# A change to a kernel

A Trainium2 kernel in raw Bass. Each change is traced through the code before it is run; then its result is given, and at the end why.

## The inputs

From the reference program:

~~~python
D_MODEL = 1024
BATCH = 1
SEQ = 512
DEPTH = 2
EXPAND = 2
D_MIX = EXPAND * D_MODEL
D_CONV = D_MIX // 2
D_RET = D_MIX - D_CONV
CONV_GROUPS = 8
CONV_K = 3
RET_HEADS = 8
RET_HEAD_DIM = D_RET // RET_HEADS
CHUNK = 128
ROPE_BASE = 10000.0
NORM_EPS = 1e-6
IN_COLS = 4 * D_CONV + 4 * D_RET
N_META = 16
EPS = 1e-6
SSD_D_INNER = 2 * D_MODEL
SSD_HEAD_DIM = 64
SSD_HEADS = SSD_D_INNER // SSD_HEAD_DIM
SSD_GROUPS = 8
SSD_HPG = SSD_HEADS // SSD_GROUPS
SSD_STATE = 128
SSD_CONV = 4
SSD_CHUNK = 128
SSD_CONV_DIM = SSD_D_INNER + 2 * SSD_GROUPS * SSD_STATE
SSD_IN_DIM = SSD_D_INNER + SSD_CONV_DIM + SSD_HEADS
MLA_HEADS = 16
MLA_NOPE = 64
MLA_ROPE = 32
MLA_V = 64
MLA_QK = MLA_NOPE + MLA_ROPE
MLA_Q_RANK = 384
MLA_KV_RANK = 256
MLA_IN_DIM = MLA_Q_RANK + MLA_KV_RANK + MLA_ROPE
ROPE_THETA = 10000.0
ATTN_BLOCK = 128
D_FF = 4 * D_MODEL
N_SSD_LAYERS = (DEPTH + 1) // 2
N_MLA_LAYERS = DEPTH // 2
_drawn_inputs = setup_inputs
def setup_inputs(seed=0):
    out = dict(first_inputs(seed))
    for name, value in second_inputs(seed + 1).items():
        if name != "x":
            out[name + "_2"] = value
    return out
def setup_inputs(seed=0):
    import zlib
    import numpy as np
    out = dict(_drawn_inputs(seed))
    spreads = {}
    factors = {'ln_mix_2': 3.541,
     'ln_mlp_2': 3.41,
     'ssd_conv_b_2': 3.505,
     'ssd_norm_2': 5.149,
     'mla_q_a_norm_2': 8.0,
     'mla_kv_a_norm_2': 8.0,
     'mla_q_norm_2': 8.0,
     'mla_k_norm_2': 8.0,
     'ssd_d_2': 4.262}
    for name, (base, spread) in spreads.items():
        noise = np.random.default_rng([zlib.crc32(name.encode()), seed]).standard_normal(out[name].shape)
        drawn = base * np.exp(spread * noise) if base else spread * noise
        out[name] = __import__('jax').numpy.asarray(drawn.astype(out[name].dtype))
    for name, factor in factors.items():
        out[name] = (out[name] * factor).astype(out[name].dtype)
    return out
~~~

## The kernel

This version passes the check below. Parts that the changes do not touch are left out, as marked.

~~~python
import numpy as np
import concourse.bass as bass
from concourse import mybir
from concourse.alu_op_type import AluOpType as ALU
F32 = mybir.dt.float32
F32R = mybir.dt.float32r
BF16 = mybir.dt.bfloat16
I32 = mybir.dt.int32
ACT = mybir.ActivationFunctionType
AX_X = mybir.AxisListType.X
AX_XY = mybir.AxisListType.XY
P = 128
D = 1024
KT = D // P
SEQ = 512
NOPE, ROPE = 64, 32
QK = NOPE + ROPE
META = 16
L = META + SEQ
HALF = L // 2
# ... lines 21 to 28 left out
MLP = QUARTERS * 2 * KT
U_DT = LAYERS1 * LAYER1
U_SSD = U_DT + 1
U_SSD_OUT = U_SSD + GROUPS * GROUP
U_MLP0 = U_SSD_OUT + 2 * KT
U_MLA = U_MLP0 + MLP
U_MLA_V = U_MLA + 6
U_PAIR = U_MLA_V + 2
PAIRS = 8
U_MLA_OUT = U_PAIR + PAIRS
U_MLP1 = U_MLA_OUT + KT
UNITS = U_MLP1 + MLP
# ... lines 41 to 45 left out
    at = 0
# ... lines 47 to 70 left out
SIGNALS = (
    "load0", "load1", "ones_in", "const", "pos", "cols", "x0", "x1", "x2", "x3", "meta", "decay", "table", "stored",
    "w_hi", "w_lo", "unit",
    "sq", "sq_sum", "ssq", "norm_total", "mean", "mean_ln", "rinv0", "newton", "h_hi", "h_lo",
    "scaled_table",
    "ang", "reduce", "angle", "trig", "signed", "u_pad",
    "conv_x", "conv_b", "conv_r", "tap", "conv_y", "c", "cz_in", "cz", "rz_in", "rz", "v_t", "v_turned", "v", "q_part", "q_read",
    "q_rot", "k_part", "k_read", "k_rot", "scores", "decayed", "ret", "ret_sq", "ret_total", "ret_y",
    "mix_y", "mix_hi", "mix",
    "o", "o_sq", "ossq", "post_total", "post_o", "resid",
    "add", "relu", "relu_sq", "hidden_hi", "hidden",
    "dt_scaled", "dt_a", "dt_v", "dt_turned", "dt_end", "lifted", "z_in", "z2",
    "tap2", "conv2", "silu", "b_turned", "bt2", "cb_sum", "cb", "x_turned", "xdt", "states_sum",
    "state", "a_row", "decay1", "masked", "decay2", "c_dec", "weighted", "y_part", "skip", "gated", "y_sq",
# ... lines 85 to 91 stand in the diff
NC = L // Q
HG = 4
HC = 64 * HG
STATES = NC - 1
STEPS_OF_STATE = 2 * STATES - 1
U_KV, U_KPE, U_Q = U_MLA, U_MLA + 2, U_MLA + 3
U_V = (U_MLA + 6, U_MLA + 8)
U_PAIRS = [U_MLA + 7] + [U_MLA + 8 + pair for pair in range(1, PAIRS)]
LOADED = list(range(UNITS))
LOADED[U_KPE:U_Q + 3] = [U_MLA + 5, U_MLA + 2, U_MLA + 3, U_MLA + 4]
LOADED[U_MLA + 7:U_MLA + 9] = [U_PAIR, U_MLA_V + 1]
QT = SEQ // P
KEYS = [META + P * (t + 1) for t in range(QT)]
# ... lines 105 to 108 left out
FREED = (("pt", -2), ("exp2", -2), ("exp2", -1), ("exp2", -1)) * 2
QK_HALF = HALF + 2
QK_WIDE = 4 * QK_HALF
def halves(t):
    return t.rearrange("p (a c) -> p a c", a=2)
class Memory:
    def __init__(self, nc, ins, out):
        self.nc, self.ins, self.out = nc, ins, out
        self.S = {name: nc.alloc_semaphore("s_" + name) for name in SIGNALS}
        self.top = -(-nc.sbuf_base // 32) * 32
        self.resid = self.sbuf("resid", [P, KT, L])
        base = self.top
        self.h_hi = self.sbuf("h_hi", [P, KT, L], F32R)
        h_lo_at = self.top
        self.h_lo = self.sbuf("h_lo", [P, KT, L], F32R)
        mix_hi_at = self.top
        self.mix_hi = self.sbuf("mix_hi", [P, 2 * KT, L], F32R)
        mix_lo_at = self.top
# ... lines 127 to 129 left out
        self.w_lo = self.sbuf("w_lo", [P, 4, 8 * P], F32R)
        self.cols = self.sbuf("cols", [P, N_COLS])
        self.ident = self.sbuf("ident", [P, P])
        self.ones = self.sbuf("ones", [P, P])
# ... lines 134 to 138 left out
        self.square = self.sbuf("square", [P, 2, L])
# ... lines 140 to 143 left out
        self.psum = nc.alloc_psum_tensor("psum", [P, 8, 512], F32)
        self.scale = self.sbuf("scale", [P, L])
        shared = self.top
# ... lines 147 to 150 left out
        o_at = self.top
# ... lines 152 to 156 left out
        assert self.top >= o_at + 4 * KT * SEQ
# ... lines 158 to 160 left out
        self.top = shared
        self.xs = self.sbuf("xs", [P, 2 * KT, L], at=mix_lo_at)
        self.zs = self.sbuf("zs", [P, 2 * KT, L], at=mix_hi_at)
        self.xdte = self.sbuf("xdte", [P, STATES, HC], at=self.top)
        self.part = self.sbuf("part", [P, 2, L])
        self.cdec = self.sbuf("cdec", [P, 2, L - Q])
        self.flat_xdt = self.sbuf("flat_xdt", [P, NC * HC], at=self.top)
        self.xdt = self.sbuf("xdt", [P, NC, HC])
        self.state = self.sbuf("state", [P, STATES, HC])
        self.btt = self.sbuf("btt", [P, STATES, P])
        self.cbd = self.sbuf("cbd", [P, L])
        self.bt, self.ct = self.sbuf("bt", [P, L]), self.sbuf("ct", [P, 2, L])
        self.y2 = self.sbuf("y2", [P, 2, L])
        self.lift = self.sbuf("lift", [P, 2, 3 + L])
        self.rows = self.sbuf("rows", [P, L], BF16)
        self.dt_tok, self.neg_a = self.sbuf("dt_tok", [P, NC, 32]), self.sbuf("neg_a", [P, NC, 32])
        self.dte, self.fall = self.sbuf("dte", [P, NC, 32]), self.sbuf("fall", [P, NC, 32])
        self.a = self.sbuf("a", [P, 1])
        self.top = shared
        self.v_all = self.sbuf("v_all", [P, QT + 1, 2 * PAIRS * 64], at=base)
        at = base + 4 * (QT + 1) * 2 * PAIRS * 64
        self.mean2 = self.sbuf("mean2", [P, QK_WIDE], at=at)
        self.newton2 = self.sbuf("newton2", [P, QK_WIDE], at=at + 4 * QK_WIDE)
        rinv2 = self.sbuf("rinv2_0", [P, QK_WIDE], at=at + 8 * QK_WIDE)
        assert at + 12 * QK_WIDE <= h_lo_at + 4 * KT * L
        self.rinv2 = (rinv2, self.sbuf("rinv2_1", [P, QK_WIDE]))
        self.lat = self.sbuf("lat", [P, 5, L], at=self.top)
        self.q2, self.k2 = self.sbuf("q2", [P, 2, 2, SEQ]), self.sbuf("k2", [P, 2, 2, L])
        self.p = self.sbuf("p", [P, 2, L])
        self.kpe, self.ksq = self.sbuf("kpe", [P, L]), self.sbuf("ksq", [P, L])
        self.kpe_part = self.sbuf("kpe_part", [P, 2, QK_HALF])
# ... lines 192 to 197 stand in the diff
        size = int(np.prod(shape[1:])) * (2 if dt == BF16 else 4)
        start = self.top if at is None else at
        if at is None:
            self.top += -(-size // 32) * 32
        return self.nc.alloc_sbuf_tensor_at("sb_" + name, shape, dt, offset=start)
    def col(self, name, i=0, rows=slice(0, P)):
        return self.cols[rows, COLS[name] + i:COLS[name] + i + 1]
    def both(self, bank):
        return self.psum[:, bank:bank + 2, 0:HALF]
    def flat(self, at, n):
        return self.psum[:, :, :].rearrange("p b c -> p (b c)")[:, at:at + n]
    def group_out(self, grp, c):
        return (self.y2, self.scaled)[grp % 2][:, c, :]
    def q_scale(self, pair, h, t):
        at = QK_HALF * (2 * h + t // 2) + HALF + t % 2
        return self.rinv2[pair % 2][:, at:at + 1]
# ... lines 214 to 219 left out
def span(n):
    return (META, (SEQ,)) if n in (0, 1, 5) else (0, (HALF, HALF))
def columns(n):
    return slice(span(n)[0], L)
def loaded(u):
    if U_SSD_OUT <= u < U_MLP0:
        m, half = OUT_UNITS[u - U_SSD_OUT]
# ... lines 227 to 231 left out
def sync_program(g, e):
    S = g.S
    for u in range(UNITS):
        if u >= 2:
            e.wait_ge(S["w_lo"], u - 1)
        e.dma_start(g.w_raw[:, u % 2, :], g.ins["weights"][loaded(u)]).then_inc(S[f"load{u % 2}"], 16)
        if u == 1:
            for i in range(4):
                sync_x(g, e, i)
            for to, name in ((g.ident, "ident"), (g.ident16, "ident16"), (g.mask_t, "mask_t"),
                             (g.mask, "mask"), (g.sel, "sel")):
                e.dma_start(to[:, :], g.ins[name]).then_inc(S["const"], 16)
    for m in range(KT):
        e.wait_ge(S["add"], ADD_MLP1 + (QUARTERS - 1) * KT + m + 1)
        e.dma_start(g.out[:, m, :], g.resid[:, m, META:L]).then_inc(S["stored"], 16)
    e.wait_ge(S["stored"], 16 * KT)
def pool_low(g, e, first, last):
    S = g.S
    for u in range(first, last):
        e.wait_ge(S["w_hi"], u + 1)
# ... lines 252 to 258 stand in the diff
    for i, tile, at, first, last in plan or [(i, i, bank, i == 0, i == 7) for i in range(8)]:
        for n, (w, xs) in enumerate(((g.w_hi, x_hi), (g.w_hi, x_lo), (g.w_lo, x_hi))):
            c = c0
            for b, wd in enumerate(width):
                mm = e.matmul(g.psum[0:m, at + b, 0:wd], w[:, slot, P * i:P * i + m],
                              xs[:, tile, c:c + wd], start=first and n == 0, stop=last and n == 2)
                c += wd
    return mm
def pe_norm_sum(g, e, n, m):
    S = g.S
    c, widths = span(n)
    e.wait_ge(S["sq"], n * KT + m + 1)
    for b, w in enumerate(widths):
        mm = e.matmul(g.psum[:, 6 + b, 0:w], g.ones[:, :], g.square[:, m % 2, c:c + w],
# ... lines 273 to 275 left out
def pe_units_behind_norm(g, e, n, units, banks, sums=False):
    S = g.S
    c0, widths = span(n)
    e.wait_ge(S["w_lo"], units[-1] + 1)
    for i in range(KT):
        e.wait_ge(S["h_lo"], n * KT + i + 1)
        for u, bank in zip(units, banks):
            mm = pe_unit(g, e, u, bank, (g.h_hi, g.h_lo), c0, widths,
                         [(i, i, bank, i == 0, i == KT - 1)])
# ... lines 285 to 288 left out
def pe_norm(g, e, n):
    S = g.S
# ... lines 291 to 293 left out
    for b, w in enumerate(widths):
        e.matmul(g.psum[:, 6 + b, 0:w], g.ones[:, :], g.ssq[:, c:c + w], start=True, stop=False)
        mm = e.matmul(g.psum[:, 6 + b, 0:w], g.ones[:, :], g.square[:, 1, c:c + w], start=False,
# ... lines 297 to 299 left out
def pe_head(g, e, l, f):
    S = g.S
# ... lines 302 to 311 left out
    else:
        e.wait_ge(S["w_lo"], u + 1)
        pe_unit(g, e, u, 0, x, META, (SEQ,)).then_inc(S["unit"], 1)
        e.wait_ge(S["conv_b"], t)
        e.wait_ge(S["w_lo"], u + 2)
        pe_unit(g, e, u + 1, 1, x, META, (SEQ,)).then_inc(S["unit"], 1)
        e.wait_ge(S["cz_in"], t)
    e.wait_ge(S["w_lo"], u + 3)
# ... lines 320 to 322 left out
    e.wait_ge(S["w_lo"], u + 4)
# ... lines 324 to 328 left out
    for j in range(SEQ // P):
        mm = e.transpose(g.psum[:, 7, P * j:P * j + P], g.v_t[:, P * j:P * j + P], g.ident[:, :])
    mm.then_inc(S["v_turned"], 1)
    e.wait_ge(S["q_read"], t + 1)
    e.wait_ge(S["w_lo"], u + 5)
    pe_unit(g, e, u + 4, 0, x, META, (SEQ,)).then_inc(S["unit"], 1)
    e.wait_ge(S["k_rot"], t + 1)
    for j in range(SEQ // P):
        if j == 2:
            e.wait_ge(S["k_read"], t + 1)
            e.wait_ge(S["w_lo"], u + 6)
# ... lines 340 to 344 left out
    e.wait_ge(S["w_lo"], u + 7)
# ... lines 346 to 351 left out
        mm = e.matmul(g.psum[:, 6, P * j:SEQ], g.v[:, j, :], g.s[:, OFF1[j]:OFF1[j] + WIDE1[j]],
                      start=j == 0, stop=j == 3)
    mm.then_inc(S["ret"], 1)
    e.wait_ge(S["c"], t + 1)
    e.wait_ge(S["w_lo"], u + 8)
    pe_unit(g, e, u + 7, 3, x, META, (SEQ,)).then_inc(S["unit"], 1)
    e.wait_ge(S["ret_sq"], t + 1)
    e.matmul(g.psum[:, 7, :], g.ones[:, :], g.square[:, 0, 0:SEQ], start=True,
             stop=True).then_inc(S["ret_total"], 1)
def pe_out1(g, e, l):
    S = g.S
    for m in range(KT):
# ... lines 364 to 369 left out
        e.wait_ge(S["w_lo"], u + 1)
        pe_unit(g, e, u, j, x, META, (SEQ,),
                [(n, n, j, n == 0, False) for n in range(8)]).then_inc(S["unit"], 1)
        e.wait_ge(S["w_lo"], u + 2)
# ... lines 374 to 377 left out
def pe_post(g, e, l):
    S = g.S
    e.wait_ge(S["ossq"], (l + 1) * KT - 1)
    e.matmul(g.psum[:, 6, :], g.ones[:, :], g.ssq[:, 0:SEQ], start=True, stop=False)
    e.wait_ge(S["o_sq"], (l + 1) * KT)
    e.matmul(g.psum[:, 6, :], g.ones[:, :], g.square[:, 1, 0:SEQ], start=False,
# ... lines 384 to 386 left out
def pe_dt_turn(g, e):
    S = g.S
    e.wait_ge(S["dt_v"], DT_ROWS)
    for j in range(NC):
        e.transpose(g.psum[0:Q, 6, 32 * j:32 * j + 32], g.square[0:32, 0, Q * j:Q * j + Q],
                    g.ident[0:32, 0:32])
    for j in range(NC):
        mm = e.transpose(g.psum[0:Q, 7, 32 * j:32 * j + 32], g.y2[0:32, 1, Q * j:Q * j + Q],
                         g.ident[0:32, 0:32])
    mm.then_inc(S["dt_turned"], 1)
def pe_dt_end(g, e):
    S = g.S
    e.wait_ge(S["dt_v"], DT_TOKENS)
    e.matmul(g.psum[:, 6, 0:32 * NC], g.ident[0:Q, Q - 1:Q].to_broadcast([Q, P]),
             g.neg_a[0:Q, :, :], start=True, stop=True).then_inc(S["dt_end"], 1)
def pe_ssd_unit(g, e, grp, i, blocks=range(KT)):
    S = g.S
    u = U_SSD + GROUP * grp + i
    bank = (0, 2, 0, 2, 0, 0)[i]
    if blocks[0] == 0:
# ... lines 407 to 416 left out
        e.wait_ge(S["w_lo"], u + 1)
    mm = pe_unit(g, e, u, bank, (g.h_hi, g.h_lo), plan=[(k, k, bank, k == 0, k == 7) for k in blocks])
    if blocks[-1] == KT - 1:
        mm.then_inc(S["unit"], 1)
def pe_ssd_b_turn(g, e, grp):
    S = g.S
# ... lines 423 to 428 left out
    for j in range(STATES):
        mm = e.transpose(g.flat(6 * 512 + 128 + P * j, P)[0:Q], g.bt[:, Q * j:Q * j + Q],
                         g.ident[:, :])
    mm.then_inc(S["b_turned"], 1)
def pe_ssd_cb(g, e, grp):
    S = g.S
    e.wait_ge(S["silu"], 4 * grp + 2)
    e.wait_ge(S["lifted"], 4 * grp + 4)
    for j in range(NC):
        at = slice(Q * j, Q * j + Q)
        mm = e.matmul(g.flat(2 * 512 + 248 + Q * j, Q)[0:Q], g.bt[:, at], g.ct[:, grp % 2, at],
                      start=True, stop=True)
    mm.then_inc(S["cb_sum"], 1)
def pe_ssd_x_turn(g, e, grp, c):
    S = g.S
# ... lines 444 to 452 left out
    for j in range(NC):
        mm = e.transpose(g.flat((4, 2)[c] * 512 + 128 + P * j, P)[0:Q],
                         g.xs[:, 2 * grp + c, Q * j:Q * j + Q], g.ident[:, :])
    mm.then_inc(S["x_turned"], 1)
def pe_ssd_states(g, e, grp):
    S = g.S
# ... lines 459 to 461 left out
        mm = e.matmul(g.flat(2 * 512 + HC * j, HC), g.btt[0:Q, j, :], g.xdte[0:Q, j, :], start=True,
                      stop=True)
    mm.then_inc(S["states_sum"], 1)
def pe_ssd_a(g, e, grp, h):
    S = g.S
# ... lines 467 to 471 left out
    for half in range(2):
        mm = e.matmul(g.flat(6 * 512 + 248 + HALF * half, HALF), g.sel[0:96, n:n + 1].to_broadcast([96, P]),
                      g.rows[0:96, HALF * half:HALF * half + HALF], start=True, stop=True)
    mm.then_inc(S["a_row"], 1)
def pe_ssd_mask(g, e, grp, h):
    S = g.S
    n = HG * grp + h
    e.wait_ge(S["decay1"], n + 1)
    for half in range(2):
        e.matmul(g.flat(6 * 512 + 248 + HALF * half, HALF)[0:Q], g.sel[0:96, n:n + 1].to_broadcast([96, Q]),
                 g.rows[0:96, HALF * half:HALF * half + HALF], start=True, stop=False)
        mm = e.matmul(g.flat(6 * 512 + 248 + HALF * half, HALF)[0:Q], g.ident16[0:Q, 0:Q],
# ... lines 484 to 487 left out
    S = g.S
# ... lines 489 to 497 left out
        mm = e.matmul(out, g.xdt[0:Q, j, 64 * h:64 * h + 64], g.part[0:Q, h % 2, Q * j:Q * j + Q],
                      start=True, stop=j == 0)
# ... lines 500 to 503 left out
def pe_ssd_total(g, e, grp, bank):
    S = g.S
    e.wait_ge(S["y_sq"], 2 * grp + 2)
    for c in range(2):
        for half in range(2):
            mm = e.matmul(g.psum[:, bank + half, 0:HALF], g.ones[:, :],
                          g.square[:, c, HALF * half:HALF * half + HALF], start=c == 0, stop=c == 1)
# ... lines 511 to 525 left out
OUT_UNITS = [(0, 0), (1, 0), (0, 1), (1, 1), (2, 0), (3, 0), (2, 1), (3, 1)]
OUT_UNITS += [(m, half) for m in range(4, KT) for half in range(2)]
OUT_BANKS = (0, 2, 4, 6, 0, 2, 4, 2)
def ssd_out_done(m):
    return U_SSD_OUT + OUT_UNITS.index((m, 1)) + 1
def pe_ssd_out(g, e, m, half, tiles=range(KT)):
    S = g.S
    u, bank = U_SSD_OUT + OUT_UNITS.index((m, half)), OUT_BANKS[m]
    if tiles[0] == 0:
        e.wait_ge(S["w_lo"], u + 1)
# ... lines 536 to 546 left out
    for k in tiles:
        e.wait_ge(S["mix2"], KT * half + k + 1)
        mm = pe_unit(g, e, u, bank, (g.mix_hi, g.mix_lo),
                     plan=[(k, KT * half + k, bank, half == 0 and k == 0, half == 1 and k == KT - 1)])
    return mm
def pe_ssd(g, e):
    S = g.S
# ... lines 554 to 591 left out
    for m, half in OUT_UNITS[8:]:
# ... lines 593 to 596 left out
    S = g.S
# ... lines 598 to 603 left out
def pe_mlp(g, e, which):
    S = g.S
# ... lines 606 to 610 left out
    for qi in range(QUARTERS):
        q = QUARTERS * which + qi
        for m in range(2 if qi == 0 else 0, KT):
            n = 2 * KT * qi + m
            pe_mlp_bank_free(g, e, which, n)
            e.wait_ge(S["w_lo"], units + n + 1)
            pe_unit(g, e, units + n, mlp_bank(n), (g.h_hi, g.h_lo), c0,
                    widths).then_inc(S["unit"], 1)
        for m in range(KT):
            n = 2 * KT * qi + KT + m
            bank = mlp_bank(n)
            pe_mlp_bank_free(g, e, which, n)
            e.wait_ge(S["w_lo"], units + n + 1)
            for k in range(KT):
                if m == 0:
                    e.wait_ge(S["hidden"], q * KT + k + 1)
                mm = pe_unit(g, e, units + n, bank, (g.mix_hi, g.mix_lo), c0, widths,
                             [(k, k, bank, k == 0, k == 7)])
            mm.then_inc(S["unit"], 1)
def pe_latent(g, e):
    S = g.S
# ... lines 632 to 635 left out
    e.wait_ge(S["w_lo"], U_KPE + 1)
    pe_unit(g, e, U_KPE, 4, h).then_inc(S["unit"], 1)
    def q_unit(c):
        e.wait_ge(S["lat"], 1 + c // 2)
        e.wait_ge(S["w_lo"], U_Q + c + 1)
        pe_unit(g, e, U_Q + c, c, h, META, (SEQ,)).then_inc(S["unit"], 1)
    def q_total(c):
        e.wait_ge(S["lat_sq"], 3 + c)
        e.matmul(g.psum[:, 3, :], g.ones[:, :], g.square[:, c % 2, 0:SEQ], start=c == 0,
# ... lines 645 to 647 left out
    for c in range(2):
        e.wait_ge(S["lat_sq"], c + 1)
        for half in range(2):
            mm = e.matmul(g.psum[:, 6 + half, 0:HALF], g.ones[:, :],
                          g.square[:, c, HALF * half:HALF * half + HALF], start=c == 0, stop=c == 1)
# ... lines 653 to 655 left out
    for half in range(2):
        mm = e.matmul(g.psum[:, 4 + half, 0:HALF], g.ones[64:96, :],
                      g.ksq[64:96, HALF * half:HALF * half + HALF], start=True, stop=True)
# ... lines 659 to 663 left out
def pe_v(g, e, half):
    S = g.S
# ... lines 666 to 669 left out
    e.wait_ge(S["w_lo"], u + 1)
    for i in range(QT + 1):
        w, at = (P, META + P * i) if i < QT else (META, 0)
        bank = 4 + (5 * half + i) % 4
        if 5 * half + i >= 4:
            e.wait_ge(S["v2"], 5 * half + i - 3)
        for t in range(2):
            for n, (x, ws) in enumerate(((g.mix_hi, g.w_hi), (g.mix_lo, g.w_hi),
                                         (g.mix_hi, g.w_lo))):
                mm = e.matmul(g.psum[0:w, bank, :], x[:, 3 + t, at:at + w],
                              ws[:, u % 4, 512 * t:512 * t + 512], start=t == 0 and n == 0,
                              stop=t == 1 and n == 2)
        mm.then_inc(S["v2_sum" if i < QT else "unit"], 1)
PAIR_BLOCKS = tuple((3 * h + n, n, h, n == 0, n == 2) for h in range(2) for n in range(3))
PAIR_BLOCKS += ((6, 3, 2, True, False), (7, 4, 2, False, True))
def pe_pair_block(g, e, pair, i):
    S = g.S
    u = U_PAIRS[pair]
    if i == 0:
        e.wait_ge(S["lat_lo"], 5)
        e.wait_ge(S["w_lo"], u + 1)
        if pair:
            e.wait_ge(S["q_squared"], pair)
            e.wait_ge(S["turn"], 2 * pair + 2)
    if i == 3 and pair >= 3:
        e.wait_ge(S["mix3"], pair - 2)
    if i == 6 and pair:
        e.wait_ge(S["mean"], rs_qk(pair - 1, 1))
    c0, widths = (META, (SEQ,)) if i < 6 else (0, (HALF, HALF))
    mm = pe_unit(g, e, u, 0, (g.mix_hi, g.mix_lo), c0, widths, [PAIR_BLOCKS[i]])
    if i == 5:
        mm.then_inc(S["q_proj"], 1)
    if i == 7:
        mm.then_inc(S["unit"], 1)
def pe_pair_totals(g, e, pair, h, half):
    S = g.S
    if half == 0:
        if h == 0:
            e.wait_ge(S["q_squared"], pair + 1)
# ... lines 709 to 722 stand in the diff
    S = g.S
    pair, n = divmod(i, NS)
    h, t, at = STEPS[n]
    if n % 4 == 0:
        e.wait_ge(S["k_done"], 2 * pair + h + 1)
    if i == 0:
        e.wait_ge(S["v2"], 2 * (QT + 1))
# ... lines 730 to 736 stand in the diff
    else:
        e.matmul(g.flat(at, KEYS[t]), q, k[:, 0:KEYS[t]], start=True, stop=False)
    e.matmul(g.flat(at + KEYS[t] - P, P), g.ident16[:, :], g.mask[:, :], start=False,
             stop=True).then_inc(S["scores2"], 1)
def pe_turn_p(g, e, i):
    S = g.S
    h, t, _ = STEPS[i % NS]
    e.wait_ge(S["exp2"], i + 1)
    if i:
        e.wait_ge(S["pt"], i)
    else:
        e.wait_ge(S["v2"], 2 * (QT + 1))
# ... lines 749 to 756 stand in the diff
    h, t, _ = STEPS[n]
    head = 2 * pair + h
    e.wait_ge(S["pt"], i + 1)
    if head and n % 4 == 0:
        e.wait_ge(S["out2"], head)
    pt = g.pt[:, i % 2, :]
    dst = g.psum[:, 7, 256 * h + 64 * t:256 * h + 64 * t + 64]
# ... lines 764 to 770 stand in the diff
    e.wait_ge(S["out2"], 2 * pair + 2)
    if pair + 2 < PAIRS:
        e.wait_ge(S["turn"], 2 * (pair + 2) + 4)
    if pair:
        e.wait_ge(S["mix3"], pair)
    for t in range(QT):
        mm = e.transpose(g.psum[:, 1, P * t:P * t + P], g.out2[:, pair % 2, t, :], g.ident[:, :])
    mm.then_inc(S["out_turned"], 1)
MLA_BANKS = (0, 2, 3, 4, 5, 0, 2, 3)
FILLERS = [(m, n) for m in range(3) for n in range(PAIRS - 2)] + [(m, PAIRS - 2) for m in range(3)]
PLACES = [(NS * (PAIRS - 2) + n, at) for n, at in ((2, 0), (3, 0), (4, 0), (5, 0), (6, 0), (7, 0), (7, 1))]
PLACES += [(NS * (PAIRS - 1) + n, at) for n in range(NS) for at in range(2) if (n, at) not in ((0, 0), (4, 1))]
FILL = dict(zip(PLACES, FILLERS))
assert len(PLACES) == len(FILLERS)
def pe_mla_out(g, e, m, tiles):
    S = g.S
    u, bank = U_MLA_OUT + m, MLA_BANKS[m]
    if tiles[0] == 0:
        e.wait_ge(S["w_lo"], u + 1)
        if m == 0:
            e.wait_ge(S["q_squared"], PAIRS)
            e.wait_ge(S["turn"], 2 * PAIRS + 2)
        elif m < 3:
            e.wait_ge(S["mean"], rs_qk(PAIRS - 1, 1))
        elif m < 5:
            e.wait_ge(S["exp2"], ALL_STEPS)
        else:
            e.wait_ge(S["add"], ADD_MLA + m - 4)
    for n in tiles:
        if m < 3:
            e.wait_ge(S["mix3"], n + 1)
        mm = pe_unit(g, e, u, bank, (g.mix_hi, g.mix_lo), META, (SEQ,),
                     [(n, KT + n, bank, n == 0, n == 7)])
# ... lines 804 to 812 left out
        for half in range(2):
# ... lines 814 to 817 left out
        pair, n = divmod(i, NS)
# ... lines 819 to 860 left out
    S = g.S
# ... lines 862 to 866 left out
    S = g.S
# ... lines 868 to 871 left out
def act_norm_tile(g, e, n, m):
    S = g.S
# ... lines 874 to 881 left out
    e.activation(g.square[:, m % 2, c], g.resid[:, m, c], ACT.Square).then_inc(S["sq"], 1)
# ... lines 883 to 887 left out
    S = g.S
# ... lines 889 to 891 left out
def act_head(g, e, l, f):
    S = g.S
    t = l * HEADS1 + f
    u = l * LAYER1 + f * ITER1
    T = slice(META, L)
# ... lines 897 to 915 left out
    e.activation(g.square[:, 0, 0:SEQ], g.psum[:, 6, :], ACT.Square).then_inc(S["ret_sq"], 1)
# ... lines 917 to 921 left out
def act_out1(g, e, l):
    S = g.S
    for m in range(KT):
# ... lines 925 to 933 left out
        e.activation(g.square[:, j, 0:SEQ], g.psum[:, j, :], ACT.Square).then_inc(S["o_sq"], 1)
def act_post(g, e, l):
    S = g.S
# ... lines 937 to 947 left out
    S = g.S
# ... lines 949 to 956 left out
    S = g.S
# ... lines 958 to 964 left out
    S = g.S
# ... lines 966 to 975 left out
def act_ssd_squares(g, e, grp):
    S = g.S
    for c in range(2):
        e.wait_ge(S["gated"], 2 * grp + c + 1)
        e.activation(g.square[:, c, :], g.group_out(grp, c), ACT.Square).then_inc(S["y_sq"], 1)
def act_ssd_setup(g, e, grp):
    S = g.S
# ... lines 983 to 989 left out
    S = g.S
# ... lines 991 to 994 left out
    at = 6 * 512 + 248
# ... lines 996 to 1008 left out
    S = g.S
# ... lines 1010 to 1013 left out
    S = g.S
# ... lines 1015 to 1048 left out
def act_mlp(g, e, which):
    S = g.S
# ... lines 1051 to 1053 left out
    for qi in range(QUARTERS):
        q = QUARTERS * which + qi
        for m in range(KT):
# ... lines 1057 to 1061 left out
            e.activation(g.scaled[:, m % 2, c], g.square[:, m % 2, c],
                         ACT.Square).then_inc(S["relu_sq"], 1)
            e.activation(g.mix_hi[:, m, c], g.square[:, m % 2, c],
                         ACT.Square).then_inc(S["hidden_hi"], 1)
        for m in range(KT):
            u = units + 2 * KT * qi + KT + m
            if u + LEAD < UNITS:
                act_split(g, e, u + LEAD)
            act_add(g, e, count + qi * KT, m, 4 if which == 0 and qi == QUARTERS - 1 else None)
def act_latent(g, e):
    S = g.S
    e.dma_start(g.table[:, :], g.ins["rope_table"]).then_inc(S["table"], 16)
    act_norm(g, e, 4)
    for c in range(2):
        act_split(g, e, U_KV + c + LEAD)
        e.wait_ge(S["lat"], c + 1)
        e.activation(g.square[:, c, :], g.lat[:, c, :], ACT.Square).then_inc(S["lat_sq"], 1)
    act_split(g, e, U_KPE + LEAD)
    e.wait_ge(S["kpe_in"], 1)
    e.activation(g.ksq[64:96, :], g.p[64:96, 0, :], ACT.Square).then_inc(S["kpe_sq"], 1)
# ... lines 1082 to 1085 left out
    for c in range(3):
        act_split(g, e, U_Q + c + LEAD)
        e.wait_ge(S["lat"], 3 + c)
        e.wait_ge(S["lat_total"], max(1, c))
        e.activation(g.square[:, c % 2, 0:SEQ], g.lat[:, 2 + c, 0:SEQ],
                     ACT.Square).then_inc(S["lat_sq"], 1)
    act_rsqrt(g, e, rs_latent(1), g.mean[:, 0:SEQ], g.rinv[:, 0:SEQ])
    for c in range(3):
        e.wait_ge(S["lat_scaled"], 3 + c)
        e.activation(g.mix_hi[:, c, META:L], g.scaled[:, c % 2, 0:SEQ],
                     ACT.Copy).then_inc(S["lat_hi"], 1)
def act_v(g, e, half):
    S = g.S
    act_split(g, e, U_V[half] + LEAD)
    for i in range(QT + 1):
        w = P if i < QT else META
        if i < QT:
# ... lines 1103 to 1108 stand in the diff
    S = g.S
# ... lines 1110 to 1116 stand in the diff
    e.wait_ge(S["unit"], U_PAIRS[pair] + 1)
    if pair == 0:
        e.wait_ge(S["kpe_total"], 1)
    else:
        e.wait_ge(S["qk_total"], 2 * pair)
    e.activation(halves(g.ksq[:, :]), g.both(2), ACT.Square).then_inc(S["k_squared"], 1)
    if pair >= 2:
        e.wait_ge(S["scores2"], NS * (pair - 1))
    for h in range(2):
        rows = slice(64 * h, 64 * h + 64)
        e.activation(halves(g.k2[0:64, pair % 2, h, :]), g.both(2)[rows], ACT.Copy,
                     scale=g.col("k_norm", 1, rows)).then_inc(S["k_raw"], 1)
def act_pair_rsqrt(g, e, pair, h):
    act_rsqrt(g, e, rs_qk(pair, h), g.norms(g.mean2, h), g.norms(g.rinv2[pair % 2], h))
def act_exp(g, e, i):
    S = g.S
    pair, n = divmod(i, NS)
    h, t, at = STEPS[n]
    e.wait_ge(S["top"], i + 1)
    if i >= 2:
        e.wait_ge(S["p_turned"], i - 1)
    c = 4 * h + t
    e.activation(g.p[:, i % 2, 0:KEYS[t]], g.flat(at, KEYS[t]), ACT.Exp, bias=g.neg_top[:, n:n + 1],
                 scale=g.q_scale(pair, h, t),
                 accum_out=g.total[:, pair % 2, c:c + 1]).then_inc(S["exp2"], 1)
def act_copy_pt(g, e, i):
    S = g.S
    t = STEPS[i % NS][1]
    e.wait_ge(S["p_turned"], i + 1)
    if i >= 2:
# ... lines 1147 to 1153 stand in the diff
    S = g.S
    e.wait_ge(S["out_turned"], pair + 1)
    e.activation(g.mix_hi[:, KT + pair, META:L], g.psum[:, 1, :], ACT.Copy).then_inc(S["mix3_hi"], 1)
def act_mla(g, e):
    act_latent(g, e)
    act_v(g, e, 0)
    act_pair_q_squares(g, e, 0)
    act_pair_keys(g, e, 0)
    act_split(g, e, U_PAIRS[0] + LEAD)
    act_v(g, e, 1)
    act_split(g, e, U_PAIRS[1] + LEAD)
    for h in range(2):
        act_pair_rsqrt(g, e, 0, h)
    act_pair_q_squares(g, e, 1)
    for i in range(ALL_STEPS):
        pair, n = divmod(i, NS)
# ... lines 1170 to 1194 left out
def scalar_program(g, e):
    S = g.S
    e.dma_start(g.cols[:, :], g.ins["cols"]).then_inc(S["cols"], 16)
    e.dma_start(g.ones[:, :], g.ins["ones"]).then_inc(S["ones_in"], 16)
# ... lines 1199 to 1227 left out
    S = g.S
# ... lines 1229 to 1237 left out
    S = g.S
# ... lines 1239 to 1244 left out
    S = g.S
# ... lines 1246 to 1254 left out
    S = g.S
# ... lines 1256 to 1260 left out
    S = g.S
# ... lines 1262 to 1265 left out
    S = g.S
# ... lines 1267 to 1272 left out
def dve_turns(g, e, n, turn):
    S = g.S
    s, whole = 7 * n, g.k
    e.tensor_scalar(whole[:, :], g.q[:, :], 1 / (2 * np.pi), turn, ALU.mult,
# ... lines 1277 to 1282 left out
def dve_reduced(g, e, n, turn, table):
    S = g.S
# ... lines 1285 to 1294 left out
    e.tensor_scalar(red, red, 2 * np.pi * turn, PI_BELOW, ALU.add,
# ... lines 1296 to 1299 left out
    S = g.S
# ... lines 1301 to 1306 left out
def dve_rotate(g, e, bank, out, part, read, final, t):
    S = g.S
    half = P // 2
    e.tensor_tensor(g.rot[0:half, 0, :], g.psum[half:P, bank, :], g.sin_r[half:P, :],
                    ALU.mult).then_inc(S[part], 1)
    e.wait_ge(S[part], 2 * t + 1)
    e.tensor_tensor(g.rot[half:P, 0, :], g.psum[0:half, bank, :], g.sin_r[0:half, :],
                    ALU.mult).then_inc(S[part], 1)
    e.wait_ge(S[part], 2 * t + 2)
    e.tensor_tensor(g.rot[:, 1, :], g.psum[:, bank, :], g.cos_r[:, :],
# ... lines 1317 to 1321 left out
    S = g.S
# ... lines 1323 to 1327 left out
def dve_head(g, e, l, f):
    S = g.S
    t = l * HEADS1 + f
    u = l * LAYER1 + f * ITER1
    T = slice(META, L)
# ... lines 1333 to 1362 left out
    def decayed(j):
        at = slice(OFF1[j], OFF1[j] + WIDE1[j])
# ... lines 1365 to 1397 left out
def dve_out1(g, e, l):
    S = g.S
    for m in range(KT - 1):
        e.wait_ge(S["o_sq"], l * KT + m + 1)
        e.wait_ge(S["ossq"], l * KT + m) if l * KT + m else None
        e.tensor_tensor(g.ssq[:, 0:SEQ], g.ssq[:, 0:SEQ], g.square[:, m % 2, 0:SEQ],
                        ALU.add).then_inc(S["ossq"], 1)
def dve_post(g, e, l):
    S = g.S
    T = slice(META, L)
# ... lines 1408 to 1432 left out
def dve_dt(g, e):
    S = g.S
    v, dt, ex = g.cbd[:, :], g.square[:, 0, :], g.part[:, 1, :]
# ... lines 1436 to 1463 left out
def dve_dt_rows(g, e):
    S = g.S
    v, dt, rest, sums, rows = g.cbd[:, :], g.square[:, 0, :], g.part[:, 0, :], g.y2[:, 1, :], g.rows
# ... lines 1467 to 1473 left out
    for j in range(NC):
        at = slice(Q * j, Q * j + Q)
# ... lines 1476 to 1479 left out
    e.tensor_copy(rows[:, :], sums).then_inc(S["dt_v"], 1)
    e.wait_ge(S["dt_v"], n + 1)
    e.tensor_tensor(rest, sums, rows[:, :], ALU.subtract).then_inc(S["dt_v"], 1)
    e.wait_ge(S["dt_v"], n + 2)
    e.tensor_copy(rows[32:64, :], rest[32:64, :]).then_inc(S["dt_v"], 1)
    e.tensor_copy(rows[64:96, :], rest[64:96, :]).then_inc(S["dt_v"], 1)
    e.wait_ge(S["dt_v"], n + 4)
    e.tensor_tensor(rest[64:96, :], rest[64:96, :], rows[64:96, :],
                    ALU.subtract).then_inc(S["dt_v"], 1)
    e.wait_ge(S["dt_v"], n + 5)
    e.tensor_copy(rows[64:96, :], rest[64:96, :]).then_inc(S["dt_v"], 1)
def dve_dt_tokens(g, e):
    S = g.S
    e.wait_ge(S["dt_turned"], 1)
    for out, bank, sign in ((g.dt_tok, 6, 1.0), (g.neg_a, 7, -1.0)):
        e.tensor_scalar(out[0:Q, :, :], g.psum[0:Q, bank, 0:32 * NC].rearrange("p (j h) -> p j h", h=32),
                        sign, None, ALU.mult).then_inc(S["dt_v"], 1)
def dve_dt_end(g, e):
    S = g.S
# ... lines 1499 to 1509 left out
    S = g.S
# ... lines 1511 to 1517 left out
    S = g.S
# ... lines 1519 to 1522 left out
    S = g.S
# ... lines 1524 to 1542 left out
def dve_ssd_xdt(g, e, grp, c):
    S = g.S
# ... lines 1545 to 1548 left out
    at, h0 = slice(P * c, P * c + P), HG * grp + 2 * c
# ... lines 1550 to 1554 left out
    S = g.S
# ... lines 1556 to 1570 left out
    S = g.S
# ... lines 1572 to 1578 left out
    S = g.S
# ... lines 1580 to 1588 left out
    S = g.S
# ... lines 1590 to 1595 left out
    S = g.S
# ... lines 1597 to 1601 left out
def dve_ssd_mean(g, e, grp, bank):
    e.wait_ge(g.S["group_total"], grp + 1)
    dve_mean(g, e, g.both(bank), 1.0 / 256, g.mean[:, 0:L])
def dve_ssd_normed(g, e, grp):
    S = g.S
# ... lines 1607 to 1613 left out
    S = g.S
# ... lines 1615 to 1632 left out
    S = g.S
# ... lines 1634 to 1673 left out
def dve_norm_tile(g, e, norm, m):
    S = g.S
    c = columns(norm)
    dve_norm_low(g, e, norm, m)
    if m < KT - 1:
# ... lines 1679 to 1682 left out
        e.tensor_tensor(g.ssq[:, c], g.ssq[:, c], g.square[:, m % 2, c], ALU.add).then_inc(S["ssq"], 1)
def dve_ssd_out(g, e):
    S = g.S
# ... lines 1686 to 1690 left out
def dve_mlp(g, e, which):
    S = g.S
# ... lines 1693 to 1699 left out
    for qi in range(QUARTERS):
        q = QUARTERS * which + qi
        for m in range(KT):
            n, k = q * KT + m + 1, 2 * KT * qi + m
            e.wait_ge(S["unit"], units + k + 1)
            if n > 2:
                e.wait_ge(S["hidden_hi"], n - 2)
            e.scalar_tensor_tensor(part(g.square[:, m % 2, c]), product(k), 0.0,
                                   part(g.scale[:, c]), ALU.max, ALU.mult).then_inc(S["relu"], 1)
            e.wait_ge(S["relu_sq"], n)
            e.wait_ge(S["hidden_hi"], n)
            e.tensor_tensor(g.mix_lo[:, m, c], g.scaled[:, m % 2, c],
                            g.mix_hi[:, m, c].bitcast(F32), ALU.subtract).then_inc(S["hidden"], 1)
        for m in range(KT):
            k = 2 * KT * qi + KT + m
            e.wait_ge(S["unit"], units + k + 1)
            r = part(g.resid[:, m, c])
# ... lines 1717 to 1722 stand in the diff
    gains = g.col("q_norm")
    e.tensor_scalar(gains, gains, QK ** 0.5, None, ALU.mult).then_inc(S["q_gain"], 1)
    e.memset(g.kpe_part[:, :, HALF:QK_HALF], QK * EPS).then_inc(S["kpe_part"], 1)
    def normed(n, c, width, gain, to, c0):
        e.wait_ge(S["lat"], n)
        e.scalar_tensor_tensor(g.scaled[:, c % 2, 0:width], g.lat[:, n - 1, 0:width], gain,
                               g.rinv[:, 0:width], ALU.mult, ALU.mult).then_inc(S["lat_scaled"], 1)
        e.wait_ge(S["lat_hi"], n)
        e.tensor_tensor(g.mix_lo[:, to, c0:c0 + width], g.scaled[:, c % 2, 0:width],
                        g.mix_hi[:, to, c0:c0 + width].bitcast(F32),
                        ALU.subtract).then_inc(S["lat_lo"], 1)
    for c in range(2):
        e.wait_ge(S["unit"], U_KV + c + 1)
        e.tensor_tensor(halves(g.lat[:, c, :]), g.both(2 * c), halves(g.scale[:, :]),
                        ALU.mult).then_inc(S["lat"], 1)
# ... lines 1738 to 1748 left out
    e.scalar_tensor_tensor(g.kpe[a], kpe[a], g.col("k_norm", rows=a), g.table[a, :], ALU.mult,
                           ALU.mult).then_inc(S["turn"], 1)
    e.wait_ge(S["lat_lo"], 2)
    e.scalar_tensor_tensor(g.scaled[a, 1, :], kpe[s], g.col("k_norm", rows=s), g.table[s, :],
                           ALU.mult, ALU.mult).then_inc(S["turn"], 1)
    e.wait_ge(S["turn"], 2)
    e.tensor_tensor(g.kpe[a], g.kpe[a], g.scaled[a, 1, :], ALU.add).then_inc(S["kpe"], 1)
    for c in range(3):
        e.wait_ge(S["unit"], U_Q + c + 1)
        e.tensor_tensor(g.lat[:, 2 + c, 0:SEQ], g.psum[:, c, :], g.scale[:, META:L],
                        ALU.mult).then_inc(S["lat"], 1)
        if c == 1:
            e.wait_ge(S["kpe_total"], 1)
            e.tensor_scalar(g.kpe_part[:, :, 0:HALF], g.both(4), QK * EPS, None,
# ... lines 1763 to 1769 left out
def dve_pair_plain(g, e, pair):
    S = g.S
# ... lines 1772 to 1775 left out
    if pair >= 2:
        e.wait_ge(S["scores2"], NS * (pair - 1))
    e.tensor_scalar(g.q2[0:64, pair % 2, :, :], g.psum[0:64, 0:2, :],
                    g.col("q_norm", rows=slice(0, 64)), None, ALU.mult).then_inc(S["q_plain"], 1)
def dve_pair_turn(g, e, pair, part):
    S = g.S
    a, s = slice(64, 96), slice(96, 128)
    out, other = g.q2[a, pair % 2, :, :], g.scaled[a, :, 0:SEQ]
    if part == 0:
        e.scalar_tensor_tensor(out, g.psum[a, 0:2, :], g.col("q_norm", rows=a),
                               g.table[a, META:L].unsqueeze(1).to_broadcast([32, 2, SEQ]), ALU.mult,
                               ALU.mult).then_inc(S["turn"], 1)
    elif part == 1:
        if pair:
            e.wait_ge(S["q2"], pair)
        e.scalar_tensor_tensor(other, g.psum[s, 0:2, :], g.col("q_norm", rows=s),
                               g.table[s, META:L].unsqueeze(1).to_broadcast([32, 2, SEQ]), ALU.mult,
                               ALU.mult).then_inc(S["turn"], 1)
    else:
        e.wait_ge(S["turn"], 2 * pair + 4)
        e.tensor_tensor(out, out, other, ALU.add).then_inc(S["q2"], 1)
def dve_pair_mean(g, e, pair, h):
    S = g.S
    e.wait_ge(S["qk_total"], 2 * pair + h + 1)
# ... lines 1800 to 1804 left out
def dve_pair_newton(g, e, pair, h, part):
    S = g.S
    n = rs_qk(pair, h)
    mean, y, t = (g.norms(to, h) for to in (g.mean2, g.rinv2[pair % 2], g.newton2))
# ... lines 1809 to 1817 left out
def dve_pair_keys(g, e, pair, h, part):
    S = g.S
    r = g.norms(g.rinv2[pair % 2], h).rearrange("p (a c) -> p a c", a=2)
    k = halves(g.k2[:, pair % 2, h, :])
    if part == 0:
        e.wait_ge(S["newton"], 3 * rs_qk(pair, h))
        if pair >= 2:
            e.wait_ge(S["scores2"], NS * (pair - 1))
        e.tensor_tensor(k[64:96], halves(g.kpe[64:96, :]), r[64:96, :, 0:HALF],
                        ALU.mult).then_inc(S["k_rot2"], 1)
    else:
        e.wait_ge(S["k_raw"], 2 * pair + h + 1)
        e.tensor_tensor(k[0:64], k[0:64], r[0:64, :, 0:HALF], ALU.mult).then_inc(S["k_done"], 1)
def dve_top(g, e, i):
    S = g.S
    pair, n = divmod(i, NS)
    h, t, at = STEPS[n]
    e.wait_ge(S["scores2"], i + 1)
    if i >= NS:
        e.wait_ge(S["exp2"], i - NS + 1)
    e.tensor_reduce(g.top2[:, n:n + 1], g.flat(at, KEYS[t]), AX_X, ALU.max).then_inc(S["top_raw"], 1)
    e.wait_ge(S["top_raw"], i + 1)
    e.scalar_tensor_tensor(g.neg_top[:, n:n + 1], g.top2[:, n:n + 1], -1.0, g.q_scale(pair, h, t),
                           ALU.mult, ALU.mult).then_inc(S["top"], 1)
def dve_finish(g, e, pair, h):
    S = g.S
    head = 2 * pair + h
# ... lines 1845 to 1849 left out
    e.wait_ge(S["share"], head + 1)
    e.tensor_tensor(g.out2[:, pair % 2, :, 64 * h:64 * h + 64],
                    g.psum[:, 7, 256 * h:256 * h + 256].rearrange("p (t d) -> p t d", d=64),
                    share.unsqueeze(2).to_broadcast([P, QT, 64]), ALU.mult).then_inc(S["out2"], 1)
def dve_pair_out(g, e, pair):
    S = g.S
# ... lines 1856 to 1870 left out
        pair, n = divmod(i, NS)
# ... lines 1872 to 1905 left out
    S = g.S
# ... lines 1907 to 1911 left out
def vector_program(g, e):
    S = g.S
# ... lines 1914 to 1921 left out
            dve_turns(g, e, 0, 0.25)
        if m == 2:
            dve_reduced(g, e, 0, 0.25, g.cos)
        if m == 3:
            dve_turns(g, e, 1, 0.0)
        if m == 4:
            dve_reduced(g, e, 1, 0.0, g.sin)
    dve_norm(g, e, 0)
    dve_tables_done(g, e)
    for l in range(LAYERS1):
        for f in range(HEADS1):
            dve_head(g, e, l, f)
        dve_out1(g, e, l)
# ... lines 1935 to 1940 stand in the diff
    dve_mla_out(g, e)
    dve_mlp(g, e, 1)
def build(nc, ins, out):
    g = Memory(nc, ins, out)
    with nc.Block() as block:
        @block.sync
        def _(e):
            sync_program(g, e)
        @block.gpsimd
        def _(e):
            pool_program(g, e)
        @block.scalar
        def _(e):
# ... lines 1954 to 1960 left out
def layout(x, positions, pre_norm, w_in, conv_w, w_out, post_norm, meta_tokens_2, ln_mix_2,
# ... lines 1962 to 2001 left out
    q = mla_w_q_b_2[0].reshape(3, P, 2 * PAIRS, QK)
    half = NOPE + ROPE // 2
    q = np.concatenate([q, q[..., half:], q[..., NOPE:half]], axis=3)
    k = kv[:, :, :, 0].reshape(2, P, PAIRS, P)
    for pair in range(PAIRS):
# ... lines 2007 to 2010 left out
    assert len(units) == UNITS
    weights = np.stack(units).transpose(0, 2, 1, 3).reshape(UNITS, P, 8 * P)
# ... lines 2013 to 2036 left out
    log_gamma = np.log1p(-np.exp2(-5.0 - np.arange(HEADS1)))[:, None, None]
# ... lines 2038 to 2046 left out
    return {
# ... lines 2048 to 2054 left out
        "ones": np.ones((P, P), f32),
        "ident": np.eye(P, dtype=f32),
# ... lines 2057 to 2073 left out
~~~

## The check

Each version is built for the chip and then run in the instruction-level simulator with its race detector on. The run must end, and the outputs must be finite and agree with the reference within bounds. A version can fail by a data race, a semaphore race, a deadlock, NaN or inf, wrong values, a read of memory that it has not written, or a refusal by the build. The simulator fills memory that was never written with NaN and refuses most reads of bytes that still belong to an earlier tile. The race detector takes semaphore waits and drains, with what follows from them, as order. Queue order serves between TensorE's matmuls and transposes, except in the row-tile case below; on another engine it does not order a compute instruction's write after an earlier compute instruction's read, whatever the distance. It also counts as data races, when nothing orders them, two engines on one PSUM bank and 32-partition quadrant, reads included; two matmuls from different row tiles of one tiling mode into one bank and quadrant; and two Pool instructions in which different Q7 cores both read or both write the same 16 partitions, the cores being counted from each operand's start partition. A wait on an engine's compute instruction covers its earlier compute instructions. Most reads of SBUF or PSUM bytes last written under another tensor's name are refused, padding included.

## Change 1, to the kernel above

~~~diff
--- before.py
+++ after.py
@@ -85,7 +85,7 @@
     "group_total", "group_y", "mix2_hi", "mix2",
     "lat", "lat_sq", "lat_total", "lat_scaled", "lat_hi", "lat_lo", "q_gain", "kpe_in", "kpe_sq", "kpe_total",
     "kpe_part", "kpe", "v2_sum", "v2", "q_proj", "q_squared", "k_raw", "k_squared", "q_plain", "q2",
-    "turn", "qk_total", "k_rot2", "k_done", "scores2", "top_raw", "top", "exp2", "p_turned",
+    "turn", "pad", "v_pad", "qk_total", "k_rot2", "k_done", "scores2", "top_raw", "top", "exp2", "p_turned",
     "pt_meta", "pt", "pv", "share", "out2", "out_turned", "mix3_hi", "mix3",
 )
 Q = 88
@@ -192,6 +192,7 @@
         self.table = self.sbuf("table", [P, L])
         self.pt = self.sbuf("pt", [P, 2, L + P - META])
         self.out2 = self.sbuf("out2", [P, 2, QT, P])
+        self.head_rows, self.qk_rows = self.sbuf("head_rows", [P, 2, P]), self.sbuf("qk_rows", [P, 1])
         self.top2, self.neg_top = self.sbuf("top", [P, NS]), self.sbuf("neg_top", [P, NS])
         self.total, self.share = self.sbuf("total", [P, 2, NS]), self.sbuf("share", [P, 2, NS])
     def sbuf(self, name, shape, dt=F32, at=None):
@@ -252,7 +253,13 @@
         e.tensor_tensor(g.w_lo[:, u % 4, :], g.w_raw[:, u % 2, :], g.w_hi[:, u % 4, :].bitcast(F32),
                         ALU.subtract).then_inc(S["w_lo"], 1)
 def pool_program(g, e):
-    pool_low(g, e, 0, UNITS)
+    S = g.S
+    pool_low(g, e, 0, U_MLA + 8)
+    e.wait_ge(S["w_lo"], U_MLA + 8)
+    e.wait_ge(S["unit"], U_Q + 3)
+    e.memset(g.v_all[:, QT, :], 0.0).then_inc(S["v_pad"], 1)
+    e.wait_ge(S["v_pad"], 1)
+    pool_low(g, e, U_MLA + 8, UNITS)
 def pe_unit(g, e, u, bank, x, c0=0, width=(HALF, HALF), plan=None, m=P):
     x_hi, x_lo = x
     slot = u % 4
@@ -709,14 +716,15 @@
             e.wait_ge(S["k_raw"], 2 * pair + 2)
         else:
             e.wait_ge(S["mean"], rs_qk(pair, 0))
-    rows = slice(64 * h, 64 * h + 64)
+    if pair == 0:
+        e.wait_ge(S["pad"], PADS)
     bank = 2 + half
-    e.matmul(g.psum[:, bank, 0:HALF], g.ones[rows, :], g.ksq[rows, HALF * half:HALF * half + HALF],
+    e.matmul(g.psum[:, bank, 0:HALF], g.head_rows[:, h, :], g.ksq[:, HALF * half:HALF * half + HALF],
              start=True, stop=True)
     for c in range(2):
         t = 2 * half + c
-        mm = e.matmul(g.psum[:, bank, HALF + c:HALF + c + 1], g.square[0:QK, h, P * t:P * t + P],
-                      g.ones[0:QK, 0:1], start=True, stop=True)
+        mm = e.matmul(g.psum[:, bank, HALF + c:HALF + c + 1], g.square[:, h, P * t:P * t + P],
+                      g.qk_rows[:, :], start=True, stop=True)
     if half:
         mm.then_inc(S["qk_total"], 1)
 def pe_scores(g, e, i):
@@ -730,7 +738,7 @@
     done, step = FREED[n][0], i + FREED[n][1]
     if step >= 0:
         e.wait_ge(S[done], step + 1)
-    q, k = g.q2[0:QK, pair % 2, h, P * t:P * t + P], g.k2[0:QK, pair % 2, h, :]
+    q, k = g.q2[:, pair % 2, h, P * t:P * t + P], g.k2[:, pair % 2, h, :]
     if t == QT - 1:
         e.matmul(g.flat(at, META), q, k[:, 0:META], start=True, stop=True)
         e.matmul(g.flat(at + META, SEQ), q, k[:, META:L], start=True, stop=False)
@@ -749,8 +757,8 @@
     p = g.p[:, i % 2, :]
     for j in range(t + 1):
         e.transpose(g.psum[:, 6, P * j:P * j + P], p[:, META + P * j:META + P * j + P], g.ident[:, :])
-    to = g.psum[0:META, 4, 0:P] if t == QT - 1 else g.psum[0:META, 6, P * (t + 1):P * (t + 2)]
-    e.transpose(to, p[:, 0:META], g.ident[:, :]).then_inc(S["p_turned"], 1)
+    to = g.psum[:, 4, 0:P] if t == QT - 1 else g.psum[:, 6, P * (t + 1):P * (t + 2)]
+    e.transpose(to, p[:, 0:P], g.ident[:, :]).then_inc(S["p_turned"], 1)
 def pe_times_v(g, e, i):
     S = g.S
     pair, n = divmod(i, NS)
@@ -764,7 +772,7 @@
     for j in range(t + 1):
         e.matmul(dst, pt[:, P * j:P * j + P], g.v_all[:, j, 64 * head:64 * head + 64], start=j == 0,
                  stop=False)
-    e.matmul(dst, pt[0:META, P * (t + 1):P * (t + 2)], g.v_all[0:META, QT, 64 * head:64 * head + 64],
+    e.matmul(dst, pt[:, P * (t + 1):P * (t + 2)], g.v_all[:, QT, 64 * head:64 * head + 64],
              start=False, stop=True).then_inc(S["pv"], 1)
 def pe_out_turn(g, e, pair):
     S = g.S
@@ -1103,6 +1111,8 @@
             e.wait_ge(S["v2_sum"], QT * half + i + 1)
         else:
             e.wait_ge(S["unit"], U_V[half] + 1)
+        if half == 0 and i == QT:
+            e.wait_ge(S["v_pad"], 1)
         e.activation(g.v_all[0:w, i, 512 * half:512 * half + 512], g.psum[0:w, 4 + (5 * half + i) % 4, :],
                      ACT.Copy).then_inc(S["v2"], 1)
 def act_pair_q_squares(g, e, pair):
@@ -1110,7 +1120,7 @@
     e.wait_ge(S["q_proj"], pair + 1)
     if pair:
         e.wait_ge(S["qk_total"], 2 * pair)
-    e.activation(g.square[0:QK, :, 0:SEQ], g.psum[0:QK, 0:2, :],
+    e.activation(g.square[:, :, 0:SEQ], g.psum[:, 0:2, :],
                  ACT.Square).then_inc(S["q_squared"], 1)
 def act_pair_keys(g, e, pair):
     S = g.S
@@ -1147,7 +1157,7 @@
         e.wait_ge(S["pv"], i - 1)
     full = P * min(t + 2, QT)
     if t == QT - 1:
-        e.activation(g.pt[0:META, i % 2, SEQ:SEQ + P], g.psum[0:META, 4, 0:P],
+        e.activation(g.pt[:, i % 2, SEQ:SEQ + P], g.psum[:, 4, 0:P],
                      ACT.Copy).then_inc(S["pt_meta"], 1)
     e.activation(g.pt[:, i % 2, 0:full], g.psum[:, 6, 0:full], ACT.Copy).then_inc(S["pt"], 1)
 def act_pair_out(g, e, pair):
@@ -1717,6 +1727,17 @@
             e.tensor_tensor(r, r, product(k), ALU.add).then_inc(S["add"], 1)
             if which == 0 and qi == QUARTERS - 1:
                 dve_norm_tile(g, e, 4, m)
+PADS = 7
+def dve_pads(g, e):
+    S = g.S
+    e.memset(g.q2[96:128, :, :, :], 0.0).then_inc(S["pad"], 1)
+    e.memset(g.k2[96:128, :, :, :], 0.0).then_inc(S["pad"], 1)
+    e.memset(g.head_rows[:, :, :], 0.0).then_inc(S["pad"], 1)
+    e.memset(g.qk_rows[:, :], 0.0).then_inc(S["pad"], 1)
+    e.wait_ge(S["pad"], 4)
+    for h in range(2):
+        e.memset(g.head_rows[64 * h:64 * h + 64, h, :], 1.0).then_inc(S["pad"], 1)
+    e.memset(g.qk_rows[0:QK, :], 1.0).then_inc(S["pad"], 1)
 def dve_latent(g, e):
     S = g.S
     a, s = slice(64, 96), slice(96, 128)
@@ -1935,6 +1956,7 @@
         dve_post(g, e, l)
     dve_ssd(g, e)
     dve_ssd_out(g, e)
+    dve_pads(g, e)
     dve_mlp(g, e, 0)
     dve_norm(g, e, 4)
     dve_mla(g, e)
~~~

### Trace

1. Hunks in diff order.
   - SIGNALS: adds semaphores `pad` and `v_pad`.
   - Memory: adds `head_rows` [128,2,128] (1024 B) and `qk_rows` [128,1] (32 B padded) after `out2`.
   - `pool_program`: splits the low-part loop at `U_MLA + 8` and puts a memset of `v_all[:, QT, :]` between, counted on `v_pad`.
   - `pe_pair_totals`: key totals contract 128 rows of `ksq` against `head_rows`; query totals contract 128 rows of `square` against `qk_rows`; waits `pad` >= 7.
   - `pe_scores`: `q2` and `k2` are read on 128 rows, formerly 96.
   - `pe_turn_p`: the meta transpose takes `p[:, 0:P]` and writes 128 rows of bank 4 or 6.
   - `pe_times_v`: the meta product contracts 128 rows of `pt` and `v_all[:, QT]`, formerly 16.
   - `act_v`: waits `v_pad` before its first write of the meta row block.
   - `act_pair_q_squares`: squares 128 rows, formerly 96.
   - `act_copy_pt`: copies 128 rows of bank 4.
   - `dve_pads`: seven memsets, called between `dve_ssd_out` and `dve_mlp(g, e, 0)`.

2. Semaphore counts. `pad`: q2, k2, head_rows and qk_rows make 4; two head_rows halves and one qk_rows make 3 more. The total is 7, equal to `PADS`. The inner `e.wait_ge(S["pad"], 4)` separates the zero fills from the ones written over them. `v_pad` receives one increment, and both waits are for 1. These close.

3. Pool split: can it deadlock? The first part covers units 0 to U_MLA+7. Its last trip waits `w_hi` >= U_MLA+8. ACT splits `U_V[0] + LEAD` = U_MLA+6+LEAD at the start of `act_v(0)`, before the copies that wait on `v_pad`, so any LEAD of at least 1 has issued unit U_MLA+7 by then. Pool then waits `unit` >= U_Q+3 = U_MLA+6. The Q units need `w_lo` up to U_MLA+6, already given. `pe_v(0)` uses unit U_MLA+6 and needs `w_lo` U_MLA+7, also given. Nothing visible before `v_pad` needs unit U_MLA+8's low part. No cycle follows from the printed lines.

4. Is the `v_all` memset safe? `v_all` starts at `base`; row QT occupies bytes 16384 to 20480. `h_hi` has 8*528*4 = 16896 B, so the row covers the last 512 B of `h_hi` and the first 3584 B of `h_lo`. Their last readers are the latent units, ending with the Q units, and `unit` >= U_Q+3 orders them. `mean2` begins at 20480, so nothing overlaps it. ACT's writes of rows 0:16 follow `v_pad`. The Pool's waits on `w_lo` before and `v_pad` after keep the memset apart from its neighbours. Rows 16:128 hold zeros under the name `v_all`.

5. Totals. `ksq` is written on all 128 rows by the Square in `act_pair_keys`. `square` is now written on all 128 rows, and bank rows 96:128 hold the swapped rotary columns that `layout` concatenates (96 + 32 = 128), so they are finite. `qk_rows` is zero from row 96, and `head_rows[:, h]` is one only on its head's 64 rows. The sums keep their former values. `head_rows` lies after `out2`, beyond `lat`, which the next step locates.

6. `q2[96:128]` and `k2[96:128]`: who last wrote these bytes before `pe_scores`? `dve_pads` writes zeros before MLP 0. The allocation lines are `self.lat = self.sbuf("lat", [P, 5, L], at=self.top)` and then `self.q2, self.k2 = ...` with no `at`. In `sbuf`, `if at is None: self.top += ...` advances the top only for a tensor without `at`. So `lat` does not advance it, and `q2` starts at the same byte as `lat`.
   - `lat`: 5*528*4 = 10560 B, offsets 0 to 10560.
   - `q2`: 2*2*512*4 = 8192 B, offsets 0 to 8192.
   - `k2`: 2*2*528*4 = 8448 B, offsets 8192 to 16640.
   `lat` therefore covers all of `q2` and the first 2368 B of `k2`: slot 0 head 0 (2112 B) and 256 B of head 1.

7. Is `lat` written after the pads, on those rows? `dve_pads` is called before `dve_mlp(g, e, 0)`; `dve_mla` comes later. `dve_latent` runs `e.tensor_tensor(halves(g.lat[:, c, :]), ...)` for c = 0, 1 and `e.tensor_tensor(g.lat[:, 2 + c, 0:SEQ], ...)` for c = 0, 1, 2. All take 128 partitions, so rows 96:128 are included. Slices 0 and 1 fill offsets 0 to 4224; slices 2, 3, 4 fill 2048 B each from 4224, 6336 and 8448. Slot 0 of `q2` (offsets 0 to 4096) is overwritten in rows 96:128 in full.

8. Does anything restore the rows? `dve_pair_plain` writes `q2[0:64]`. `dve_pair_turn` writes `g.q2[a, ...]` with `a = slice(64, 96)`. `act_pair_keys` writes `k2[0:64]`, and `dve_pair_keys` writes `k[64:96]` and rescales `k[0:64]`. No printed writer touches 96:128 after the latent stage, and the pads are called once. So at i = 0 `pe_scores` takes `g.q2[:, 0, 0, 0:128]`, whose rows 96:128 were last written under the name `lat`. The check refuses such a read. If allowed, the scores would gain a sum over 32 rows of leftover query and key `lat` data and come out wrong.

9. Is the overwrite possibly a race instead? Pads and `lat` writes are both DVE instructions, and the wait on `pad` 4 completes the q2 and k2 memsets before the latent writes. The `lat` readers are finished under the ordering that already guards the overlapping `q2[0:96]` writes, and the new reads sit behind the existing waits of `pe_scores`. The pads' own overwrite of SSD scratch follows `dve_ssd_out`, by whose adds the SSD output units, and through `mix2` all group work, are complete; the body of `dve_ssd_out` is left out.

10. Remaining places. `p[:, 0:P]` is within the 144 keys written even for t = 0. The meta transpose now gives finite probabilities in rows 16:128, multiplied by zeros of `v_all`. Bank 4 is widened from one quadrant to four, but score matmuls and copies there span all partitions and already include quadrant 0. The memset starts 0, 64 and 96 with 128, 64, 32 or 96 rows are ordinary partition ranges. SBUF growth is 1056 B in the MLA region; the total cannot be formed since several allocations are left out.

11. Weighing. The pool split, the counts and the other widened operands hold. The zero rows of `q2`, and part of those of `k2`, are destroyed by `lat`, which shares their bytes, and the first score matmul reads them on every schedule. The refusal of a read of another tensor's bytes comes before any comparison of wrong values. The forecast is failure at the first `pe_scores`, by reading data still belonging to `lat`.

Verdict before the run: it reads memory that it has not written, or goes out of bounds (chance of passing: 4 in 100).

### Result

The version read memory that it had not written, or went out of bounds.

~~~text
RuntimeError: Attempt to read data for sbuf tensor sb_q2_115 (id: 72) accessed memory that's potentially conflicting with
  - sb_lat_114 (line 203, 
~~~

## Trying a fix

Steps 6 to 8 found it: the message's `sb_q2_115` is the `q2` read in `pe_scores`, and `sb_lat_114`, with line 203, the conflicting tensor; the text is cut there. Rows 96:128 of `q2` and `k2` need their zeros after the last use of `lat`.

~~~diff
--- before.py
+++ after.py
@@ -735,4 +735,5 @@
         e.wait_ge(S["k_done"], 2 * pair + h + 1)
     if i == 0:
+        e.wait_ge(S["pad"], PADS + 2)
         e.wait_ge(S["v2"], 2 * (QT + 1))
     done, step = FREED[n][0], i + FREED[n][1]
@@ -1728,12 +1729,10 @@
             if which == 0 and qi == QUARTERS - 1:
                 dve_norm_tile(g, e, 4, m)
-PADS = 7
+PADS = 5
 def dve_pads(g, e):
     S = g.S
-    e.memset(g.q2[96:128, :, :, :], 0.0).then_inc(S["pad"], 1)
-    e.memset(g.k2[96:128, :, :, :], 0.0).then_inc(S["pad"], 1)
     e.memset(g.head_rows[:, :, :], 0.0).then_inc(S["pad"], 1)
     e.memset(g.qk_rows[:, :], 0.0).then_inc(S["pad"], 1)
-    e.wait_ge(S["pad"], 4)
+    e.wait_ge(S["pad"], 2)
     for h in range(2):
         e.memset(g.head_rows[64 * h:64 * h + 64, h, :], 1.0).then_inc(S["pad"], 1)
@@ -1797,4 +1796,8 @@
     if pair >= 2:
         e.wait_ge(S["scores2"], NS * (pair - 1))
+    if pair == 0:
+        e.wait_ge(S["lat_lo"], 5)
+        e.memset(g.q2[96:128, :, :, :], 0.0).then_inc(S["pad"], 1)
+        e.memset(g.k2[96:128, :, :, :], 0.0).then_inc(S["pad"], 1)
     e.tensor_scalar(g.q2[0:64, pair % 2, :, :], g.psum[0:64, 0:2, :],
                     g.col("q_norm", rows=slice(0, 64)), None, ALU.mult).then_inc(S["q_plain"], 1)
~~~

`lat_lo` 5 follows every DVE read of `lat` and, through `lat_hi`, the ACT squares, so the zeros land last and keep the names `q2` and `k2`. The totals wait for 5 pads and the first score for 7, so no wait precedes its own source. No space is added. The left-out order of `dve_mla` and a second fault hidden in the widened reads remain as smaller risks. Chance of passing: 86 in 100.

The patched version passed the check.

The run confirms the new zero fill's order and counts in the simulator; the patched version was not run on a chip. It cures the fault: the zeros follow the last use of `lat`. The fill no longer stands before MLP 0 but on the way to the first scores. The `lat_lo` and `pe_scores` waits are likely already implied, and neither was tested alone. Advancing the top past `lat` should also keep the early zeros, if space allows, but it was not tried.

## Why change 1 failed

The deciding rule, in the message and the check's text, is that most reads of bytes last written under another tensor's name are refused, here the score matmul's read of `q2`. The kernel before the change read only rows `0:QK` of `q2` and `k2`, and the pair writers rewrite those after `lat`. On a chip the code's overlap would add 32 rows of `lat` products to scores of the even pairs, which use slot 0 of `q2` and `k2`: harm, not run there.

The trace in hindsight. Steps 6 to 8 decided it and hold. The result confirms the conflict between `q2` and `lat`; the `k2` overlap follows from the same sums but is not named in the message.

Step 9 left the body of `dve_ssd_out` unseen, step 3 assumed LEAD of at least 1, and step 10 could not form the space total. The patched version's pass closes the last two: step 10's space in the build, step 3's LEAD in the simulator. For step 9 it covers `head_rows` and `qk_rows`, which are still filled there, but not the early `q2` and `k2` fills, which have moved. The wrong scores in step 8 were not run. No second fault was named.

To carry over. When an instruction is widened onto padding rows zeroed once in advance, check every tensor that shares their bytes, however it was placed, for any write to those rows between the zero fill and the last widened read.
